# A change to a kernel

A Trainium2 kernel in Tile. Each change is traced through the code before it is run; then its result is given, and at the end why.

## The inputs

From the reference program:

~~~python
D_MODEL = 1024
BATCH = 1
SEQ = 1024
DEPTH = 1
EXPAND = 2
D_MIX = EXPAND * D_MODEL
HEAD_DIM = 64
D_SSD = D_MIX // 2
D_SB = D_MIX - D_SSD
N_SSD_HEADS = D_SSD // HEAD_DIM
N_SB_HEADS = D_SB // HEAD_DIM
SSD_GROUPS = 2
SSD_STATE = 128
CONV_WIDTH = 4
D_CONV = D_SSD + 2 * SSD_GROUPS * SSD_STATE
SSD_CHUNK = 128
SB_BLOCK = 128
D_FF = -(-8 * D_MODEL // (3 * 256)) * 256
N_MOD = 6
EPS = 1e-6
IN_SPLITS = [int(s) for s in np.cumsum([D_SSD, D_CONV, N_SSD_HEADS, D_SB, D_SB])]
D_IN_PROJ = IN_SPLITS[-1] + D_SB
kernel_name = "hymba_ssd_stickbreaking_adaln_block"
_drawn_inputs = setup_inputs
def setup_inputs(seed: int = 0) -> dict:
    key = jax.random.key(seed)
    ks = jax.random.split(key, 24)
    f32 = jnp.float32
    nrm = lambda k, shape, s: jax.random.normal(k, shape, f32) * s
    dt0 = jnp.exp(jax.random.uniform(ks[8], (DEPTH, N_SSD_HEADS), f32,
                                     float(np.log(1e-3)), float(np.log(1e-1))))
    dt_bias = dt0 + jnp.log(-jnp.expm1(-dt0))
    return {
        "x": nrm(ks[0], (BATCH, SEQ, D_MODEL), 1.0),
        "c": nrm(ks[1], (BATCH, D_MODEL), 1.0),
        "w_ada": nrm(ks[2], (DEPTH, D_MODEL, N_MOD * D_MODEL), 0.5 * D_MODEL ** -0.5),
        "b_ada": nrm(ks[3], (DEPTH, N_MOD * D_MODEL), 0.01),
        "norm1_w": 1.0 + nrm(ks[4], (DEPTH, D_MODEL), 0.02),
        "w_in": nrm(ks[5], (DEPTH, D_MODEL, D_IN_PROJ), D_MODEL ** -0.5),
        "conv_w": nrm(ks[6], (DEPTH, CONV_WIDTH, D_CONV), CONV_WIDTH ** -0.5),
        "conv_b": nrm(ks[7], (DEPTH, D_CONV), 0.01),
        "dt_bias": dt_bias,
        "a_log": jnp.log(jax.random.uniform(ks[9], (DEPTH, N_SSD_HEADS), f32, 1.0, 16.0)),
        "d_skip": 1.0 + nrm(ks[10], (DEPTH, N_SSD_HEADS), 0.02),
        "ssd_norm_w": 1.0 + nrm(ks[11], (DEPTH, D_SSD), 0.02),
        "q_norm_w": 1.0 + nrm(ks[12], (DEPTH, HEAD_DIM), 0.02),
        "k_norm_w": 1.0 + nrm(ks[13], (DEPTH, HEAD_DIM), 0.02),
        "w_out": nrm(ks[14], (DEPTH, D_MIX, D_MODEL), D_MIX ** -0.5),
        "norm2_w": 1.0 + nrm(ks[15], (DEPTH, D_MODEL), 0.02),
        "w_gate": nrm(ks[16], (DEPTH, D_MODEL, D_FF), D_MODEL ** -0.5),
        "w_up": nrm(ks[17], (DEPTH, D_MODEL, D_FF), D_MODEL ** -0.5),
        "w_down": nrm(ks[18], (DEPTH, D_FF, D_MODEL), D_FF ** -0.5),
    }
def setup_inputs(seed=0):
    import zlib
    import numpy as np
    out = dict(_drawn_inputs(seed))
    spreads = {}
    factors = {'b_ada': 4.602,
     'norm1_w': 8.0,
     'conv_b': 47.218,
     'd_skip': 64.0,
     'ssd_norm_w': 24.376,
     'q_norm_w': 8.0,
     'k_norm_w': 8.0,
     'norm2_w': 8.0}
    for name, (base, spread) in spreads.items():
        noise = np.random.default_rng([zlib.crc32(name.encode()), seed]).standard_normal(out[name].shape)
        drawn = base * np.exp(spread * noise) if base else spread * noise
        out[name] = __import__('jax').numpy.asarray(drawn.astype(out[name].dtype))
    for name, factor in factors.items():
        out[name] = (out[name] * factor).astype(out[name].dtype)
    return out
~~~

## The kernel

This version passes the check below. Parts that the changes do not touch are left out, as marked.

~~~python
from contextlib import ExitStack
import concourse.bass as bass
import concourse.tile as tile
from concourse import mybir
from concourse.masks import make_identity
F32 = mybir.dt.float32
F32R = mybir.dt.float32r
I32 = mybir.dt.int32
AF = mybir.ActivationFunctionType
ALU = mybir.AluOpType
PSUM = bass.MemoryType.PSUM
DRAM = bass.MemoryType.DRAM
P = 128
S = 1024
D = 1024
KT = D // P
TB = S // P
H = 16
HD = 64
NG = 2
DFF = 2816
NFF = DFF // P
EPS = 1e-6
RSQRT_MAGIC = 1597463007.0
def build(tc, t, dbg=None, stop=None):
    nc = tc.nc
    dbg = dbg or {}
    dma = nc.sync.dma_start
    st = ExitStack()
    def mm(out, lhsT, rhs, start, stop):
        nc.tensor.matmul(out, lhsT, rhs, start=start, stop=stop)
    def mm3(out, sh, sl, mh, ml, start, stop):
        mm(out, sh, mh, start, False)
        mm(out, sh, ml, False, False)
        mm(out, sl, mh, False, stop)
    def f32(ap):
        return ap.bitcast(F32)
    def lo_of(lo, src, hi):
        nc.vector.tensor_tensor(out=lo, in0=src, in1=f32(hi), op=ALU.subtract)
    x_d = t["x"][0]
    w_ada = t["w_ada"][0]
    w_in = t["w_in"][0]
    w_out = t["w_out"][0]
    w_gate, w_up, w_down = t["w_gate"][0], t["w_up"][0], t["w_down"][0]
    def kview(w, c0, n):
        return w[:, c0:c0 + n].rearrange("(k p) c -> p k c", p=P)
    const = st.enter_context(tc.tile_pool(name="const", bufs=1))
    dram = st.enter_context(tc.tile_pool(name="dram", bufs=1, space=DRAM))
    xbc_s = dram.tile([NG, 6, P, S], F32, name="xbc_s")
    csT_s = dram.tile([P, P], F32, name="csT_s")
    yssd_s = dram.tile([TB, P, KT, P], F32, name="yssd_s")
    ysb_s = dram.tile([TB, 2, 2, HD, KT, P], F32, name="ysb_s")
    ident = const.tile([P, P], F32, name="ident")
    make_identity(nc, ident)
    ones = const.tile([P, P], F32, name="ones")
    nc.gpsimd.memset(ones, 1.0)
    tri = const.tile([P, P], F32, name="tri")
    nc.gpsimd.affine_select(out=tri, in_=ones, compare_op=ALU.is_ge, fill=0.0, base=0,
                            pattern=[[1, P]], channel_multiplier=-1)
    sfx = const.tile([P, P], F32, name="sfx")
    nc.gpsimd.affine_select(out=sfx, in_=ones, compare_op=ALU.is_ge, fill=0.0, base=-1,
                            pattern=[[-1, P]], channel_multiplier=1)
    cols0 = const.tile([P, 80], F32, name="cols0")
    cols1 = const.tile([P, 62], F32, name="cols1")
    badaT = cols0[:, 8:56]
    n1T, n2T, ssdnT = cols0[:, 56:64], cols0[:, 64:72], cols0[:, 72:80]
    convw, convb = cols1[:, 0:48], cols1[:, 48:60]
    qnw, knw = cols1[:, 60:61], cols1[:, 61:62]
    cond = const.tile([P, KT], F32, name="cond")
    modT = const.tile([P, 16], F32, name="modT")
    sc2 = const.tile([P, KT], F32, name="sc2")
    yssq = const.tile([P, NG * TB], F32, name="yssq")
    sh2 = modT[:, 0:8]
    tiny = st.enter_context(tc.tile_pool(name="tiny", bufs=2))
    def rsqrt(n, src, scale, tag):
        v = tiny.tile([P, n], F32, tag=tag + "v", name="rs_v")
        y = tiny.tile([P, n], F32, tag=tag + "y", name="rs_y")
        u = tiny.tile([P, n], F32, tag=tag + "u", name="rs_u")
        nc.vector.tensor_scalar(out=v, in0=src, scalar1=scale, scalar2=EPS, op0=ALU.mult, op1=ALU.add)
        nc.vector.tensor_scalar(out=y.bitcast(I32), in0=v.bitcast(I32), scalar1=-0.5,
                                scalar2=RSQRT_MAGIC, op0=ALU.mult, op1=ALU.add)
        for _ in range(3):
            nc.vector.tensor_tensor(out=u, in0=y, in1=y, op=ALU.mult)
            nc.vector.scalar_tensor_tensor(out=u, in0=u, scalar=-0.5, in1=v, op0=ALU.mult, op1=ALU.mult)
            nc.vector.scalar_tensor_tensor(out=y, in0=u, scalar=1.5, in1=y, op0=ALU.add, op1=ALU.mult)
        return y
    def ada_acc(pool, j, acctag, accbufs, rawtag, rawbufs, rawpool=None):
        c0 = 2 * D + 512 * j
        acc = pool.tile([P, 512], F32, tag=acctag, bufs=accbufs, name="acc")
        for k in range(KT):
            raw = (rawpool or pool).tile([P, 512], F32, tag=rawtag, bufs=rawbufs, name="adaraw")
            dma(out=raw, in_=w_ada[k * P:(k + 1) * P, c0:c0 + 512])
            if k == 0:
                nc.vector.tensor_scalar(out=acc, in0=raw, scalar1=cond[:, 0:1], scalar2=None, op0=ALU.mult)
            else:
                nc.vector.scalar_tensor_tensor(out=acc, in0=raw, scalar=cond[:, k:k + 1], in1=acc,
                                               op0=ALU.mult, op1=ALU.add)
        return acc
    def ada_rows(acc, gate, j, ps):
        mm(ps, ones, acc, True, True)
        g = gate[:, j * 512:(j + 1) * 512]
        nc.vector.tensor_tensor(out=g, in0=g, in1=ps, op=ALU.add)
    apool = st.enter_context(tc.tile_pool(name="apool", bufs=16))
    def page(name):
        return apool.tile([P, S], F32R, tag="page", name=name)
# ... lines 106 to 109 left out
    psz = ssd.enter_context(tc.tile_pool(name="psz", bufs=2, space=PSUM))
    pss = ssd.enter_context(tc.tile_pool(name="pss", bufs=2, space=PSUM))
    xwp = xw.enter_context(tc.tile_pool(name="xwp", bufs=3, side="right"))
    psx = xw.enter_context(tc.tile_pool(name="psx", bufs=2, space=PSUM, side="right"))
    xw_tiles = {}
    pcount = [0]
    def ps(name, tag=None):
        pcount[0] += 1
        return pss.tile([P, 512], F32, tag=tag or "ab"[pcount[0] & 1], name=name)
    def load_x_weights(g, b, compute=True):
        fb = [4 * g, 4 * g + 1, 4 * g + 2, 4 * g + 3, 8 + g, 10 + g][b]
        c0 = D + fb * P
        raw = xwp.tile([P, KT, P], F32, tag="xraw", bufs=2, name="xraw")
        hi = xwp.tile([P, KT, P], F32R, tag="xhi", name="xhi")
        lo = xwp.tile([P, KT, P], F32R, tag="xlo", name="xlo")
        dma(out=raw, in_=kview(w_in, c0, P))
        xw_tiles[g, b] = (hi, lo, fb)
        def split():
            for k2 in range(0, KT, 4):
                s = slice(k2, k2 + 4)
                nc.scalar.copy(hi[:, s], raw[:, s])
                lo_of(lo[:, s], raw[:, s], hi[:, s])
# ... lines 132 to 134 left out
    with tc.tile_pool(name="start", bufs=1) as sp:
        rows0 = sp.tile([80, P], F32, name="rows0")
# ... lines 137 to 141 left out
        xt = [sp.tile([P, D], F32, name=f"xt{i}") for i in range(TB)]
# ... lines 143 to 145 left out
        for j in range(4):
            rs = []
            for k4 in range(0, KT, 4):
                r = sp.tile([P, 4, 2, 256], F32, tag="ada_raw", bufs=5, name="ada_raw")
# ... lines 150 to 155 left out
        rows1 = sp.tile([62, P], F32, name="rows1")
# ... lines 157 to 168 left out
        ssq = sp.tile([P, TB], F32, name="ssq")
        for i in range(0, TB, 4):
            for ii in range(i, i + 4):
                junk = sp.tile([P, D], F32, tag="junk", name="junk")
# ... lines 173 to 179 left out
        for j in range(4):
            pc = ps("pc")[:, 0:4]
            acc = sp.tile([P, 512], F32, tag="acc", bufs=2, name="acc")
# ... lines 183 to 188 left out
            shc = sp.tile([P, 2], F32, tag="shc", bufs=4, name="shc")
            scc = sp.tile([P, 2], F32, tag="scc", bufs=4, name="scc")
# ... lines 191 to 194 left out
            for kk in range(2):
                k = 2 * j + kk
                for half in range(2):
                    pt = ps("pt")
# ... lines 199 to 202 left out
                    hf = sp.tile([P, 512], F32, tag="hf", bufs=3, name="hf")
# ... lines 204 to 212 left out
    def x_matmuls(g, bs):
        res = {}
        for b in bs:
            for half in range(2):
                if len(bs) > 1 and b == bs[1]:
                    res[b, half] = psz.tile([P, 512], F32, tag="pz", name="pz")
                else:
                    res[b, half] = psx.tile([P, 512], F32, tag="px", name="px")
        def one(b, half, k):
            hi, lo, _ = xw_tiles[g, b]
            s = slice(half * 512, half * 512 + 512)
            mm3(res[b, half], hi[:, k], lo[:, k], hh[k][:, s], hl[k][:, s], k == 0, k == KT - 1)
# ... lines 225 to 234 left out
    def x_block(g, bs):
        res = x_matmuls(g, bs)
        for b in bs:
            fb = xw_tiles[g, b][2]
            u = xwp.tile([P, S + 3], F32, tag="xu", bufs=2, name="xu")
# ... lines 240 to 242 left out
            v = xwp.tile([P, S], F32, tag="xv", bufs=2, name="xv")
# ... lines 244 to 248 left out
            sg = xwp.tile([P, S], F32, tag="xsg", bufs=1, name="xsg")
# ... lines 250 to 253 left out
    zp = ssd.enter_context(tc.tile_pool(name="zp", bufs=1))
    dtp = ssd.enter_context(tc.tile_pool(name="dtp", bufs=1))
    dtx = ExitStack()
    dtt = dtx.enter_context(tc.tile_pool(name="dtt", bufs=1))
    CH = TB * H
    dtw = dtt.tile([P, KT, H], F32, name="dtw")
    dma(out=dtw, in_=kview(w_in, 2560, H))
    dtw2 = dtt.tile([P, KT, 2 * H], F32R, name="dtw2")
    nc.scalar.copy(dtw2[:, :, 0:H], dtw)
    lo_of(dtw2[:, :, H:], dtw, dtw2[:, :, 0:H])
    dtu = dtt.tile([2 * H, S], F32, name="dtu")
# ... lines 265 to 271 left out
    sel = dtt.tile([2 * H, H], F32, name="sel")
# ... lines 273 to 276 left out
    bc16 = dtp.tile([P, 3, H], F32, name="bc16")
# ... lines 278 to 280 left out
    def pos_exp(out, x, n, tag):
        a = dtt.tile([P, n], F32, tag="pe_a", name="pe_a")
        nc.scalar.activation(out, x, AF.Sigmoid)
        nc.scalar.activation(a, x, AF.Sigmoid, scale=-1.0)
        nc.vector.reciprocal(a, a)
        nc.vector.tensor_tensor(out=out, in0=out, in1=a, op=ALU.mult)
    av = dtt.tile([P, H], F32, name="av")
    pos_exp(av, bc16[:, 1], H, "a")
    dtv = dtp.tile([P, CH], F32, name="dtv")
    dd = dtt.tile([P, CH], F32, name="dd")
# ... lines 291 to 293 left out
    ab = dtt.tile([P, CH], F32, name="ab")
    nc.vector.scalar_tensor_tensor(out=ab, in0=dd, scalar=-1.0, in1=dd, op0=ALU.mult, op1=ALU.min)
    ee = dtt.tile([P, CH], F32, name="ee")
    pos_exp(ee, ab, CH, "e")
    ts_ = dtt.tile([P, CH], F32, name="ts_")
# ... lines 299 to 301 left out
    s2 = dtt.tile([P, CH], F32, name="s2")
# ... lines 303 to 309 left out
    adt = dtt.tile([P, CH], F32, name="adt")
# ... lines 311 to 315 left out
    cs = dtp.tile([P, CH], F32, name="cs")
    nc.vector.tensor_copy(cs, pcs[:, 0:CH])
    ex3 = dtp.tile([P, 3 * CH], F32, name="ex3")
# ... lines 319 to 322 left out
    csT = dtt.tile([P, CH], F32, name="csT")
# ... lines 324 to 328 left out
    def ada_cols(j, acc, pc):
        for i in range(4):
            mm(pc[:, i:i + 1], acc[:, i * P:(i + 1) * P], ones[:, 0:1], True, True)
        nc.vector.tensor_tensor(out=modT[:, 4 * j - 8:4 * j - 4], in0=pc[:, 0:4],
                                in1=badaT[:, 16 + 4 * j:20 + 4 * j], op=ALU.add)
# ... lines 334 to 346 left out
    sq = ssd.enter_context(tc.tile_pool(name="sq", bufs=2, reuse_waits="tile"))
    def load_z_weights(g):
        res = []
        for k in range(KT):
            raw = zp.tile([P, 512], F32, tag="zraw", bufs=3, name="zraw")
            w = zp.tile([P, 2, 512], F32R, tag="zw", bufs=8, name="zw")
            dma(out=raw, in_=w_in[k * P:(k + 1) * P, g * 512:(g + 1) * 512])
            nc.scalar.copy(w[:, 0], raw)
            lo_of(w[:, 1], raw, w[:, 0])
            res.append(w)
        return res
    def h8(ap):
        return ap.rearrange("p (h d) -> p h d", d=HD)
    def hb(col):
        return col.unsqueeze(2).to_broadcast([P, 8, HD])
    def ssd_front(g, c, prev):
        hc = slice(c * H + g * 8, c * H + g * 8 + 8)
        xc = sq.tile([P, 6, P], F32, tag="xc", bufs=2, name="xc")
        dma(out=xc, in_=xbc_s[g, :, :, c * P:(c + 1) * P].rearrange("b p t -> p b t"))
        BT, CT = xc[:, 4], xc[:, 5]
        pt = ps("pt", "a")
        nc.tensor.transpose(out=pt[:, 0:P], in_=BT, identity=ident)
        mm(pt[:, P:2 * P], BT, CT, True, True)
        btok = sq.tile([P, P], F32, tag="btok", name="btok")
        nc.scalar.copy(btok, pt[:, 0:P])
        scT = sq.tile([P, P], F32, tag="scT", name="scT")
# ... lines 373 to 376 left out
        xdt = sq.tile([P, 512], F32, tag="xdt", name="xdt")
        nc.vector.tensor_tensor(out=h8(xdt), in0=h8(px), in1=hb(dtv[:, hc]), op=ALU.mult)
        yy = sq.tile([P, 512], F32, tag="yy", bufs=4, name="yy")
        nc.vector.tensor_tensor(out=h8(yy), in0=h8(px), in1=hb(dskip[:, g * 8:g * 8 + 8]), op=ALU.mult)
        if c + 1 < TB:
            xdd = sq.tile([P, 512], F32, tag="xdd", bufs=1, name="xdd")
            nc.vector.tensor_tensor(out=h8(xdd), in0=h8(xdt), in1=hb(edec[:, hc]), op=ALU.mult)
        if prev is not None:
            pyo = ps("pyo", "b")
            mm(pyo, CT, prev, True, True)
            yo = sq.tile([P, 512], F32, tag="yo", bufs=1, name="yo")
# ... lines 388 to 390 left out
        if c + 1 < TB:
            pst = ps("pst", "b")
            mm(pst, btok, xdd, True, True)
            new = sq.tile([P, 512], F32, tag="state", name="state")
# ... lines 395 to 400 left out
    def ssd_diag(g, c, scT, xdt, yy):
        pyd = ps("pyd", "b")
        for q in range(2):
            seg = sq.tile([P, 4, P], F32, tag="seg", bufs=3, name="seg")
# ... lines 405 to 415 left out
    def ssd_gate(g, c, zw, yy):
        tok = slice(c * P, (c + 1) * P)
        pz = psz.tile([P, 512], F32, tag="pz", name="pz")
        for k in range(KT):
            mm3(pz, hh[k][:, tok], hl[k][:, tok], zw[k][:, 0], zw[k][:, 1], k == 0, k == KT - 1)
        sz = sq.tile([P, 512], F32, tag="sz", bufs=2, name="sz")
        nc.scalar.activation(sz, pz, AF.Sigmoid)
        nc.vector.tensor_tensor(out=sz, in0=sz, in1=pz, op=ALU.mult)
        nc.vector.tensor_tensor(out=yy, in0=yy, in1=sz, op=ALU.mult)
        nc.scalar.activation(sz, yy, AF.Square, accum_out=yssq[:, g * TB + c:g * TB + c + 1])
        pyt = ps("pyt", "a")
        for i in range(4):
            nc.tensor.transpose(out=pyt[:, i * P:(i + 1) * P], in_=yy[:, i * P:(i + 1) * P], identity=ident)
        yt = sq.tile([P, 4, P], F32, tag="yt", bufs=1, name="yt")
        nc.scalar.copy(yt.rearrange("p a b -> p (a b)"), pyt)
        dma(out=yssd_s[c, :, 4 * g:4 * g + 4], in_=yt)
    def ssd_group(g):
        zw = load_z_weights(g)
        prev = None
        for c in range(0, TB, SC):
            part = []
            for cc in range(c, c + SC):
                part.append(ssd_front(g, cc, prev))
                prev = part[-1][3]
            for n, (scT, xdt, yy, _) in enumerate(part):
                ssd_diag(g, c + n, scT, xdt, yy)
            for n, (scT, xdt, yy, _) in enumerate(part):
                ssd_gate(g, c + n, zw, yy)
    SC = 1
# ... lines 445 to 451 left out
    xw.close()
    aw = ExitStack()
    apw = aw.enter_context(tc.tile_pool(name="apw", bufs=1, side="right"))
    psp = aw.enter_context(tc.tile_pool(name="psp", bufs=2, side="right", space=PSUM))
    NP = H // 2
    HP = 0
    NQS = 4
    w_pages, kp_t, qs_t, v_t = {}, {}, {}, {}
    def qkv_weights(p):
        for k in range(KT):
            raw = apw.tile([P, 3, P], F32, tag="wraw", bufs=3, name="wraw")
            w = apw.tile([P, 2, 3 * P], F32R, tag="wp", bufs=9, name="wp")
            src = w_in[k * P:(k + 1) * P, 2576:5648].rearrange("p (a c) -> p a c", c=D)[:, :, p * P:(p + 1) * P]
            dma(out=raw, in_=src)
            rf = raw.rearrange("p a c -> p (a c)")
            nc.gpsimd.tensor_scalar(out=w[:, 0], in0=rf, scalar1=1.0, scalar2=0.0, op0=ALU.mult, op1=ALU.add)
            lo_of(w[:, 1], rf, w[:, 0])
            w_pages[p, k] = w
    qkv_weights(0)
    ssd_group(1)
    if "yssd" in dbg:
# ... lines 473 to 475 left out
    if stop == "yssd":
        aw.close(); st.close(); return
    at = ExitStack()
    def apool_(name, bufs=1, **kw):
        return at.enter_context(tc.tile_pool(name=name, bufs=bufs, reuse_waits="tile", **kw))
    apq, ap1, ap2 = apool_("apq"), apool_("ap1"), apool_("ap2", 2)
    psq = apool_("psq", 1, space=PSUM)
    psl = apool_("psl", 2, space=PSUM)
    pst_ = apool_("pst", 2, space=PSUM)
    psa = apool_("psa", 1, space=PSUM)
    qs_tiles = [apq.tile([P, 2, 2, 256], F32R, name=f"qs{i}") for i in range(NQS)]
    for q in qs_tiles:
        nc.gpsimd.memset(f32(q)[64:128, 0, 1], 0.0)
        nc.gpsimd.memset(f32(q)[0:64, 1, 1], 0.0)
    idz = ap1.tile([P, S], F32, name="idz")
    nc.gpsimd.memset(idz[:, 0:S - P], 0.0)
    nc.gpsimd.tensor_copy(idz[:, S - P:], ident)
    def qkv(p, u, early):
        hp = (lambda: tc.high_priority(offset=early)) if early else ExitStack
        if u == 0:
            for hd in range(2):
                kp_t[p, hd] = apq.tile([P, S], F32R, tag="kp", bufs=4, name="kp")
        if True:
            raw = apw.tile([P, 2, 384], F32, tag="qkraw", bufs=4, name="qkraw")
            vt = apq.tile([P, 2, 2, P], F32R, tag="vt", bufs=8, name="vt")
            v_t[p, u] = vt
            def proj(pp, t2, k):
                tok = slice((2 * u + t2) * P, (2 * u + t2 + 1) * P)
                w = w_pages[p, k]
                mm3(pp[:, 0:384], hh[k][:, tok], hl[k][:, tok], w[:, 0], w[:, 1], k == 0, k == KT - 1)
            pps = []
            for t2 in range(2):
                pps.append(psp.tile([P, 512], F32, tag="pp", name="pp"))
                if u < 3:
                    for k in range(KT):
                        proj(pps[t2], t2, k)
            if u == 3:
                for k in range(KT):
                    for t2 in range(2):
                        proj(pps[t2], t2, k)
            for t2 in range(2):
                with hp():
                    nc.scalar.copy(raw[:, t2], pps[t2][:, 0:384])
            with hp():
                rv = raw[:, :, 256:384].rearrange("p t (h d) -> p t h d", d=HD)
                for t2 in range(2):
                    nc.gpsimd.tensor_scalar(out=vt[:, t2, :, 0:HD], in0=rv[:, t2], scalar1=1.0, scalar2=0.0,
                                            op0=ALU.mult, op1=ALU.add)
                    nc.vector.tensor_tensor(out=vt[:, t2, :, HD:], in0=rv[:, t2], in1=f32(vt)[:, t2, :, 0:HD],
                                            op=ALU.subtract)
                r4 = raw[:, :, 0:256].rearrange("p t (a d) -> p t a d", d=HD)
                sqv = apw.tile([P, 2, 4, HD], F32, tag="sqv", bufs=1, name="sqv")
                nc.scalar.activation(sqv.rearrange("p t a d -> p t (a d)"), raw[:, :, 0:256], AF.Square)
                red = tiny.tile([P, 8], F32, tag="qkred", name="qkred")
                nc.vector.tensor_reduce(out=red, in_=sqv.rearrange("p t a d -> p (t a) d"), op=ALU.add,
                                        axis=mybir.AxisListType.X)
                r = rsqrt(8, red, 1.0 / HD, "qk").rearrange("p (t a) -> p t a", a=4)
                for t2 in range(2):
                    nc.vector.tensor_tensor(out=r4[:, t2], in0=r4[:, t2],
                                            in1=r[:, t2].unsqueeze(2).to_broadcast([P, 4, HD]), op=ALU.mult)
            pq = psq.tile([P, 512], F32, tag="pq", name="pq")
            qs = qs_tiles[(4 * p + u) % NQS]
            qs_t[p, u] = qs
            tok = slice(u * 256, u * 256 + 256)
            with hp():
                for i in range(2):
                    for t2 in range(2):
                        nc.tensor.transpose(out=pq[:, (2 * i + t2) * P:(2 * i + t2 + 1) * P],
                                            in_=raw[:, t2, i * P:(i + 1) * P], identity=ident)
                for hd in range(2):
                    own = slice(hd * HD, hd * HD + HD)
                    oth = slice(HD - hd * HD, 2 * HD - hd * HD)
                    kp = kp_t[p, hd]
                    nc.scalar.activation(qs[own, hd, 0], pq[own, 0:256], AF.Copy, scale=qnw[own])
                    nc.scalar.activation(kp[own, tok], pq[own, 256:512], AF.Copy, scale=knw[own])
                    nc.scalar.activation(qs[oth, hd, 0], pq[own, 0:256], AF.Copy, scale=qnw[own])
                    nc.vector.scalar_tensor_tensor(out=qs[own, hd, 1], in0=pq[own, 0:256], scalar=qnw[own],
                                                   in1=f32(qs)[own, hd, 0], op0=ALU.mult, op1=ALU.subtract)
                    nc.vector.scalar_tensor_tensor(out=kp[oth, tok], in0=pq[own, 256:512], scalar=knw[own],
                                                   in1=f32(kp)[own, tok], op0=ALU.mult, op1=ALU.subtract)
    def chunks(n):
        if n <= 512:
            return [(0, n)]
        a = (n // 2 + P - 1) // P * P
        return [(a, n), (0, a)]
    def attention(p, i):
        if True:
            for hd in range(2):
                kp = kp_t[p, hd]
                ws = []
                for qb in (2 * i, 2 * i + 1):
                    n = (qb + 1) * P
                    be = ap2.tile([P, S], F32, tag="be", bufs=4, name="be")
                    pr = ap2.tile([P, S + 4], F32, tag="pr", bufs=3, name="pr")
                    qc = slice((qb & 1) * P, (qb & 1) * P + P)
                    for c0, c1 in chunks(n):
                        pl = psl.tile([P, 512], F32, tag="pl", name="pl")
                        mm(pl[:, 0:c1 - c0], qs_t[p, i][:, hd, 0, qc], kp[:, c0:c1], True, False)
                        mm(pl[:, 0:c1 - c0], qs_t[p, i][:, hd, 1, qc], kp[:, c0:c1], False, True)
                        nc.scalar.activation(pr[:, c0:c1], pl[:, 0:c1 - c0], AF.Sigmoid, scale=-1.0)
                        nc.scalar.activation(be[:, c0:c1], pl[:, 0:c1 - c0], AF.Sigmoid)
                    nc.gpsimd.tensor_scalar(out=pr[:, n:n + 1], in0=pr[:, n - 1:n], scalar1=0.0, scalar2=0.0,
                                            op0=ALU.mult, op1=ALU.add)
                    rev = pr[:, 0:n][:, ::-1]
                    nc.vector.tensor_tensor_scan(out=rev, data0=rev, data1=idz[:, S - n:][:, ::-1], initial=0.0,
                                                 op0=ALU.mult, op1=ALU.max)
                    nc.vector.tensor_tensor(out=be[:, 0:n], in0=be[:, 0:n], in1=pr[:, 1:n + 1], op=ALU.mult)
                    ws.append(be)
                wts = []
                for jp in range(i + 1):
                    pt = pst_.tile([P, 512], F32, tag="pt", name="ptw")
                    for j2 in range(2):
                        js = slice((2 * jp + j2) * P, (2 * jp + j2 + 1) * P)
                        if jp < i or j2 == 0:
                            nc.tensor.transpose(out=pt[:, j2 * 256:j2 * 256 + P], in_=ws[0][:, js], identity=ident)
                            nc.tensor.transpose(out=pt[:, j2 * 256 + P:j2 * 256 + 256], in_=ws[1][:, js], identity=ident)
                        else:
                            nc.tensor.transpose(out=pt[:, 256:384], in_=ws[1][:, js], identity=ident)
                    m = 512 if jp < i else 384
                    wh = ap2.tile([P, 512], F32R, tag="wth", bufs=3, name="wth")
                    wl = ap2.tile([P, 512], F32R, tag="wtl", bufs=3, name="wtl")
                    nc.scalar.copy(wh[:, 0:m], pt[:, 0:m])
                    lo_of(wl[:, 0:m], pt[:, 0:m], wh[:, 0:m])
                    wts.append((wh, wl))
                pa = psa.tile([P, 512], F32, tag="pa", name="pa")
                for j in range(2 * i + 2):
                    sv = v_t[p, j // 2][:, j & 1, hd]
                    wh, wl = wts[j // 2]
                    if j < 2 * i + 1:
                        o, c = pa[:, 0:256], slice((j & 1) * 256, (j & 1) * 256 + 256)
                    else:
                        o, c = pa[:, P:256], slice(256, 384)
                    mm(o, sv, wh[:, c], j == 0, False)
                    mm(o, sv, wl[:, c], False, j == 2 * i + 1)
                yt = ap2.tile([P, 2, P], F32, tag="yth", bufs=2, name="yth")
                nc.scalar.copy(yt.rearrange("p a b -> p (a b)"), pa[:, 0:256])
                dma(out=ysb_s[2 * i:2 * i + 2, hd].rearrange("t v d k c -> (v d) t k c")[:, :, p], in_=yt)
    for u in range(4):
        qkv(0, u, 0)
    for p in range(NP - 1):
        qkv_weights(p + 1)
        for i in range(4):
            p0 = tc.cur_priority
            attention(p, i)
            qkv(p + 1, i, HP * (tc.cur_priority - p0))
    aw.close()
    ou = ExitStack()
    op1 = ou.enter_context(tc.tile_pool(name="op1", bufs=2, side="right"))
    pso = ou.enter_context(tc.tile_pool(name="pso", bufs=2, side="right", space=PSUM))
    for i in range(4):
        attention(NP - 1, i)
    if "ysb" in dbg:
        dma(out=dbg["ysb"], in_=ysb_s)
    if stop == "ysb":
        at.close(); ou.close(); st.close(); return
    def out_weights(part, ct, k, w):
        raw = op1.tile([P, 512], F32, tag="oraw", bufs=3, name="oraw")
        dma(out=raw, in_=w_out[part * D + k * P:part * D + (k + 1) * P, ct * 512:ct * 512 + 512])
        if part == 0:
            nc.scalar.activation(w[:, 0:512], raw, AF.Copy, scale=ssdnT[:, k:k + 1])
            nc.vector.scalar_tensor_tensor(out=w[:, 512:], in0=raw, scalar=ssdnT[:, k:k + 1],
                                           in1=f32(w)[:, 0:512], op0=ALU.mult, op1=ALU.subtract)
        else:
            nc.scalar.copy(w[:, 0:512], raw)
            lo_of(w[:, 512:], raw, w[:, 0:512])
        return w
    def y_tiles():
        raw = op1.tile([P, KT, P], F32, tag="yraw", bufs=2, name="yraw")
        hi = op1.tile([P, KT, P], F32R, tag="yhi", name="yhi")
        lo = op1.tile([P, KT, P], F32R, tag="ylo", name="ylo")
        return raw, hi, lo
    def out_mm(hi, lo, w, ct, ks=range(KT)):
        po = pso.tile([P, 512], F32, tag="po", name="po")
        for k in ks:
            mm3(po, hi[:, k], lo[:, k], w[ct, k][:, 0:512], w[ct, k][:, 512:], k == ks[0], k == ks[-1])
        return po
    x1 = [None] * TB
    wa = {}
    def out_a(ct):
        for i in range(TB):
            raw, hi, lo = y_tiles()
            dma(out=raw, in_=yssd_s[i])
            nc.scalar.copy(hi, raw)
            lo_of(lo, raw, hi)
            if ct == 0:
                x1[i] = apool.tile([P, D], F32, tag="page", name="x1")
            xo = x1[i][:, ct * 512:ct * 512 + 512]
            nc.scalar.activation(xo, out_mm(hi, lo, wa, ct, range(0, 4)), AF.Copy, scale=yr[:, i:i + 1])
            nc.vector.scalar_tensor_tensor(out=xo, in0=out_mm(hi, lo, wa, ct, range(4, 8)),
                                           scalar=yr[:, TB + i:TB + i + 1], in1=xo, op0=ALU.mult, op1=ALU.add)
# ... lines 666 to 670 left out
    pg2 = st.enter_context(tc.tile_pool(name="pg2", bufs=8))
    def page2(name):
        return pg2.tile([P, S], F32R, tag="page2", name=name)
# ... lines 674 to 676 left out
    psr = st.enter_context(tc.tile_pool(name="psr", bufs=2, space=PSUM))
    psg = st.enter_context(tc.tile_pool(name="psg", bufs=4, space=PSUM))
    ou2 = ExitStack()
    opp = ou2.enter_context(tc.tile_pool(name="opp", bufs=1))
    g1b = opp.tile([P, D], F32, name="g1b")
    dma(out=g1b, in_=t["b_ada"][:, 2 * D:3 * D].broadcast_to([P, D]))
    wb = {}
    for ct in range(2):
        for k in range(KT):
            wb[ct, k] = out_weights(1, ct, k, opp.tile([P, S], F32R, name=f"wb{ct}{k}"))
    for j in range(2):
        acc = ada_acc(opp, j, "xt", 1, "oraw", 3, op1)
        ada_rows(acc, g1b, j, psr.tile([P, 512], F32, tag="pr", name="pc2"))
    h2h = [page(f"h2h{k}") for k in range(KT)]
    h2l = [page2(f"h2l{k}") for k in range(KT)]
    for i in range(TB):
        raw, hi, lo = y_tiles()
        rb = op1.tile([P, KT, P], F32, tag="yraw", bufs=2, name="rb")
        xt = opp.tile([P, D], F32, tag="xt", bufs=1, name="xt2")
        for hd in range(2):
# ... lines 697 to 709 left out
        tok = slice(i * P, (i + 1) * P)
        h = opp.tile([P, D], F32, tag="hn", bufs=1, name="hn")
        ssq = tiny.tile([P, 1], F32, tag="n2ssq", name="n2ssq")
# ... lines 713 to 715 left out
        for k4 in range(0, KT, 4):
            pt = psr.tile([P, 512], F32, tag="pr", name="pt2")
            for k in range(k4, k4 + 4):
                nc.tensor.transpose(out=pt[:, (k - k4) * P:(k - k4 + 1) * P], in_=h[:, k * P:(k + 1) * P], identity=ident)
            for k in range(k4, k4 + 4):
                hf = opp.tile([P, P], F32, tag="hf2", bufs=2, name="hf2")
# ... lines 722 to 728 left out
    pso = ff2.enter_context(tc.tile_pool(name="psd", bufs=2, space=PSUM, side="right"))
    fp2 = ff2.enter_context(tc.tile_pool(name="fp2", bufs=2, reuse_waits="tile"))
    g2b = fp2.tile([P, D], F32, bufs=1, name="g2b")
    dma(out=g2b, in_=t["b_ada"][:, 5 * D:6 * D].broadcast_to([P, D]))
    a_t = {}
    def gate_up(f):
        hi = fp2.tile([P, KT, 2, P], F32R, tag="ghi", name="ghi")
        lo = fp2.tile([P, KT, 2, P], F32R, tag="glo", name="glo")
        for k4 in range(0, KT, 4):
            raw = fp2.tile([P, 4, 2, P], F32, tag="graw", bufs=2, name="graw")
# ... lines 739 to 743 left out
        for half in range(2):
            s = slice(half * 512, half * 512 + 512)
            pg = psg.tile([P, 512], F32, tag="gu", name="pg")
            pu = psg.tile([P, 512], F32, tag="gu", name="pu")
# ... lines 748 to 750 left out
            sg = fp2.tile([P, 512], F32, tag="sg", bufs=2, name="sg")
# ... lines 752 to 754 left out
            ah = fp2.tile([P, 512], F32R, tag="ah", bufs=9, name="ah")
            al = fp2.tile([P, 512], F32R, tag="al", bufs=9, name="al")
# ... lines 757 to 759 left out
    def down(fs, last):
        for ct in range(2):
            cs_ = slice(ct * 512, ct * 512 + 512)
            wd = []
            for f in fs:
                raw = fp2.tile([P, 512], F32, tag="draw", bufs=2, name="draw")
                w = fp2.tile([P, 2, 512], F32R, tag="dw", bufs=5, name="dw")
# ... lines 767 to 771 left out
            for i in range(TB):
                po = pso.tile([P, 512], F32, tag="po", name="pdn")
# ... lines 774 to 781 left out
    for fs in groups:
        for f in fs:
            gate_up(f)
            if f < 2:
                acc = ada_acc(fp2, 6 + f, "sg", 2, "draw", 2)
                ada_rows(acc, g2b, f, pso.tile([P, 512], F32, tag="po", name="pc3"))
# ... lines 788 to 790 left out
_INS = ["x", "c", "w_ada", "b_ada", "norm1_w", "w_in", "conv_w", "conv_b", "dt_bias", "a_log", "d_skip",
        "ssd_norm_w", "q_norm_w", "k_norm_w", "w_out", "norm2_w", "w_gate", "w_up", "w_down"]
def kernel(**inputs):
# ... lines 794 to 798 left out
    for name in _INS:
        a = np.ascontiguousarray(inputs[name])
        arrays[f"in_{name}_dram"] = a
        t[name] = nc.dram_tensor(f"in_{name}_dram", a.shape, mybir.dt.from_np(a.dtype), kind="ExternalInput").ap()
    t["out"] = nc.dram_tensor("out_0_dram", (1, S, D), F32, kind="ExternalOutput").ap()
# ... lines 804 to 808 left out
~~~

## The check

Each version is built for the chip and then run in the instruction-level simulator with its race detector on. The run must end, and the outputs must be finite and agree with the reference within bounds. A version can fail by a data race, a semaphore race, a deadlock, NaN or inf, wrong values, a read of memory that it has not written, or a refusal by the build. The simulator fills memory that was never written with NaN and refuses most reads of bytes that still belong to an earlier tile. Tile gives a tile its slot at its first write; tiles of one tag take their slots in the order in which the code first writes them, while other ready work may be reordered; a deadlock over slots is found when the kernel is built.

## Change 1, to the kernel above

~~~diff
--- before.py
+++ after.py
@@ -27,8 +27,18 @@
     dbg = dbg or {}
     dma = nc.sync.dma_start
     st = ExitStack()
+    chain = {"on": False, "last": None}
+    def link(inst):
+        if chain["on"]:
+            if chain["last"] is not None:
+                tc.add_manual_dep(inst.ins, chain["last"].ins.name,
+                                  mybir.DependencyInfo(mybir.DependencyClass.NoSync, mybir.DependencyReason.DATA),
+                                  reason="issue order")
+            chain["last"] = inst
     def mm(out, lhsT, rhs, start, stop):
-        nc.tensor.matmul(out, lhsT, rhs, start=start, stop=stop)
+        link(nc.tensor.matmul(out, lhsT, rhs, start=start, stop=stop))
+    def tr(out, in_):
+        link(nc.tensor.transpose(out=out, in_=in_, identity=ident))
     def mm3(out, sh, sl, mh, ml, start, stop):
         mm(out, sh, mh, start, False)
         mm(out, sh, ml, False, False)
@@ -454,7 +464,7 @@
     apw = aw.enter_context(tc.tile_pool(name="apw", bufs=1, side="right"))
     psp = aw.enter_context(tc.tile_pool(name="psp", bufs=2, side="right", space=PSUM))
     NP = H // 2
-    HP = 0
+    SLOT0, FL, LEADL, FT, LAGA, LAGQ = 100, 0.5, 0.0, 0.6, 400, 0.1
     NQS = 4
     w_pages, kp_t, qs_t, v_t = {}, {}, {}, {}
     def qkv_weights(p):
@@ -487,143 +497,169 @@
     for q in qs_tiles:
         nc.gpsimd.memset(f32(q)[64:128, 0, 1], 0.0)
         nc.gpsimd.memset(f32(q)[0:64, 1, 1], 0.0)
+    pr_tiles = [ap1.tile([P, S + 4], F32, name=f"pr{i}") for i in range(3)]
+    for q in pr_tiles:
+        nc.gpsimd.memset(q[:, S:S + 1], 0.0)
     idz = ap1.tile([P, S], F32, name="idz")
     nc.gpsimd.memset(idz[:, 0:S - P], 0.0)
     nc.gpsimd.tensor_copy(idz[:, S - P:], ident)
-    def qkv(p, u, early):
-        hp = (lambda: tc.high_priority(offset=early)) if early else ExitStack
+    def qkv_unit(p, u):
         if u == 0:
             for hd in range(2):
                 kp_t[p, hd] = apq.tile([P, S], F32R, tag="kp", bufs=4, name="kp")
-        if True:
-            raw = apw.tile([P, 2, 384], F32, tag="qkraw", bufs=4, name="qkraw")
-            vt = apq.tile([P, 2, 2, P], F32R, tag="vt", bufs=8, name="vt")
-            v_t[p, u] = vt
-            def proj(pp, t2, k):
-                tok = slice((2 * u + t2) * P, (2 * u + t2 + 1) * P)
+        raw = apw.tile([P, 2, 384], F32, tag="qkraw", bufs=4, name="qkraw")
+        vt = apq.tile([P, 2, 2, P], F32R, tag="vt", bufs=8, name="vt")
+        v_t[p, u] = vt
+        for t2 in range(2):
+            pp = psp.tile([P, 512], F32, tag="pp", name="pp")
+            tok = slice((2 * u + t2) * P, (2 * u + t2 + 1) * P)
+            for k in range(KT):
                 w = w_pages[p, k]
                 mm3(pp[:, 0:384], hh[k][:, tok], hl[k][:, tok], w[:, 0], w[:, 1], k == 0, k == KT - 1)
-            pps = []
+                if k < KT - 1:
+                    yield
+            nc.scalar.copy(raw[:, t2], pp[:, 0:384])
+            rv = raw[:, t2, 256:384].rearrange("p (h d) -> p h d", d=HD)
+            nc.gpsimd.tensor_scalar(out=vt[:, t2, :, 0:HD], in0=rv, scalar1=1.0, scalar2=0.0,
+                                    op0=ALU.mult, op1=ALU.add)
+            nc.vector.tensor_tensor(out=vt[:, t2, :, HD:], in0=rv, in1=f32(vt)[:, t2, :, 0:HD], op=ALU.subtract)
+            if t2 == 0:
+                yield
+        r4 = raw[:, :, 0:256].rearrange("p t (a d) -> p t a d", d=HD)
+        sqv = apw.tile([P, 2, 4, HD], F32, tag="sqv", bufs=1, name="sqv")
+        nc.scalar.activation(sqv.rearrange("p t a d -> p t (a d)"), raw[:, :, 0:256], AF.Square)
+        red = tiny.tile([P, 8], F32, tag="qkred", name="qkred")
+        nc.vector.tensor_reduce(out=red, in_=sqv.rearrange("p t a d -> p (t a) d"), op=ALU.add,
+                                axis=mybir.AxisListType.X)
+        r = rsqrt(8, red, 1.0 / HD, "qk").rearrange("p (t a) -> p t a", a=4)
+        for t2 in range(2):
+            nc.vector.tensor_tensor(out=r4[:, t2], in0=r4[:, t2],
+                                    in1=r[:, t2].unsqueeze(2).to_broadcast([P, 4, HD]), op=ALU.mult)
+        yield
+        pq = psq.tile([P, 512], F32, tag="pq", name="pq")
+        qs = qs_tiles[(4 * p + u) % NQS]
+        qs_t[p, u] = qs
+        tok = slice(u * 256, u * 256 + 256)
+        for i in range(2):
             for t2 in range(2):
-                pps.append(psp.tile([P, 512], F32, tag="pp", name="pp"))
-                if u < 3:
-                    for k in range(KT):
-                        proj(pps[t2], t2, k)
-            if u == 3:
-                for k in range(KT):
-                    for t2 in range(2):
-                        proj(pps[t2], t2, k)
-            for t2 in range(2):
-                with hp():
-                    nc.scalar.copy(raw[:, t2], pps[t2][:, 0:384])
-            with hp():
-                rv = raw[:, :, 256:384].rearrange("p t (h d) -> p t h d", d=HD)
-                for t2 in range(2):
-                    nc.gpsimd.tensor_scalar(out=vt[:, t2, :, 0:HD], in0=rv[:, t2], scalar1=1.0, scalar2=0.0,
-                                            op0=ALU.mult, op1=ALU.add)
-                    nc.vector.tensor_tensor(out=vt[:, t2, :, HD:], in0=rv[:, t2], in1=f32(vt)[:, t2, :, 0:HD],
-                                            op=ALU.subtract)
-                r4 = raw[:, :, 0:256].rearrange("p t (a d) -> p t a d", d=HD)
-                sqv = apw.tile([P, 2, 4, HD], F32, tag="sqv", bufs=1, name="sqv")
-                nc.scalar.activation(sqv.rearrange("p t a d -> p t (a d)"), raw[:, :, 0:256], AF.Square)
-                red = tiny.tile([P, 8], F32, tag="qkred", name="qkred")
-                nc.vector.tensor_reduce(out=red, in_=sqv.rearrange("p t a d -> p (t a) d"), op=ALU.add,
-                                        axis=mybir.AxisListType.X)
-                r = rsqrt(8, red, 1.0 / HD, "qk").rearrange("p (t a) -> p t a", a=4)
-                for t2 in range(2):
-                    nc.vector.tensor_tensor(out=r4[:, t2], in0=r4[:, t2],
-                                            in1=r[:, t2].unsqueeze(2).to_broadcast([P, 4, HD]), op=ALU.mult)
-            pq = psq.tile([P, 512], F32, tag="pq", name="pq")
-            qs = qs_tiles[(4 * p + u) % NQS]
-            qs_t[p, u] = qs
-            tok = slice(u * 256, u * 256 + 256)
-            with hp():
-                for i in range(2):
-                    for t2 in range(2):
-                        nc.tensor.transpose(out=pq[:, (2 * i + t2) * P:(2 * i + t2 + 1) * P],
-                                            in_=raw[:, t2, i * P:(i + 1) * P], identity=ident)
-                for hd in range(2):
-                    own = slice(hd * HD, hd * HD + HD)
-                    oth = slice(HD - hd * HD, 2 * HD - hd * HD)
-                    kp = kp_t[p, hd]
-                    nc.scalar.activation(qs[own, hd, 0], pq[own, 0:256], AF.Copy, scale=qnw[own])
-                    nc.scalar.activation(kp[own, tok], pq[own, 256:512], AF.Copy, scale=knw[own])
-                    nc.scalar.activation(qs[oth, hd, 0], pq[own, 0:256], AF.Copy, scale=qnw[own])
-                    nc.vector.scalar_tensor_tensor(out=qs[own, hd, 1], in0=pq[own, 0:256], scalar=qnw[own],
-                                                   in1=f32(qs)[own, hd, 0], op0=ALU.mult, op1=ALU.subtract)
-                    nc.vector.scalar_tensor_tensor(out=kp[oth, tok], in0=pq[own, 256:512], scalar=knw[own],
-                                                   in1=f32(kp)[own, tok], op0=ALU.mult, op1=ALU.subtract)
+                tr(pq[:, (2 * i + t2) * P:(2 * i + t2 + 1) * P], raw[:, t2, i * P:(i + 1) * P])
+        for hd in range(2):
+            own = slice(hd * HD, hd * HD + HD)
+            oth = slice(HD - hd * HD, 2 * HD - hd * HD)
+            kp = kp_t[p, hd]
+            nc.scalar.activation(qs[own, hd, 0], pq[own, 0:256], AF.Copy, scale=qnw[own])
+            nc.scalar.activation(kp[own, tok], pq[own, 256:512], AF.Copy, scale=knw[own])
+            nc.scalar.activation(qs[oth, hd, 0], pq[own, 0:256], AF.Copy, scale=qnw[own])
+            nc.vector.scalar_tensor_tensor(out=qs[own, hd, 1], in0=pq[own, 0:256], scalar=qnw[own],
+                                           in1=f32(qs)[own, hd, 0], op0=ALU.mult, op1=ALU.subtract)
+            nc.vector.scalar_tensor_tensor(out=kp[oth, tok], in0=pq[own, 256:512], scalar=knw[own],
+                                           in1=f32(kp)[own, tok], op0=ALU.mult, op1=ALU.subtract)
     def chunks(n):
         if n <= 512:
             return [(0, n)]
         a = (n // 2 + P - 1) // P * P
         return [(a, n), (0, a)]
-    def attention(p, i):
-        if True:
-            for hd in range(2):
-                kp = kp_t[p, hd]
-                ws = []
-                for qb in (2 * i, 2 * i + 1):
-                    n = (qb + 1) * P
-                    be = ap2.tile([P, S], F32, tag="be", bufs=4, name="be")
-                    pr = ap2.tile([P, S + 4], F32, tag="pr", bufs=3, name="pr")
-                    qc = slice((qb & 1) * P, (qb & 1) * P + P)
-                    for c0, c1 in chunks(n):
-                        pl = psl.tile([P, 512], F32, tag="pl", name="pl")
-                        mm(pl[:, 0:c1 - c0], qs_t[p, i][:, hd, 0, qc], kp[:, c0:c1], True, False)
-                        mm(pl[:, 0:c1 - c0], qs_t[p, i][:, hd, 1, qc], kp[:, c0:c1], False, True)
-                        nc.scalar.activation(pr[:, c0:c1], pl[:, 0:c1 - c0], AF.Sigmoid, scale=-1.0)
-                        nc.scalar.activation(be[:, c0:c1], pl[:, 0:c1 - c0], AF.Sigmoid)
-                    nc.gpsimd.tensor_scalar(out=pr[:, n:n + 1], in0=pr[:, n - 1:n], scalar1=0.0, scalar2=0.0,
-                                            op0=ALU.mult, op1=ALU.add)
-                    rev = pr[:, 0:n][:, ::-1]
-                    nc.vector.tensor_tensor_scan(out=rev, data0=rev, data1=idz[:, S - n:][:, ::-1], initial=0.0,
-                                                 op0=ALU.mult, op1=ALU.max)
-                    nc.vector.tensor_tensor(out=be[:, 0:n], in0=be[:, 0:n], in1=pr[:, 1:n + 1], op=ALU.mult)
-                    ws.append(be)
-                wts = []
-                for jp in range(i + 1):
-                    pt = pst_.tile([P, 512], F32, tag="pt", name="ptw")
-                    for j2 in range(2):
-                        js = slice((2 * jp + j2) * P, (2 * jp + j2 + 1) * P)
-                        if jp < i or j2 == 0:
-                            nc.tensor.transpose(out=pt[:, j2 * 256:j2 * 256 + P], in_=ws[0][:, js], identity=ident)
-                            nc.tensor.transpose(out=pt[:, j2 * 256 + P:j2 * 256 + 256], in_=ws[1][:, js], identity=ident)
-                        else:
-                            nc.tensor.transpose(out=pt[:, 256:384], in_=ws[1][:, js], identity=ident)
-                    m = 512 if jp < i else 384
-                    wh = ap2.tile([P, 512], F32R, tag="wth", bufs=3, name="wth")
-                    wl = ap2.tile([P, 512], F32R, tag="wtl", bufs=3, name="wtl")
-                    nc.scalar.copy(wh[:, 0:m], pt[:, 0:m])
-                    lo_of(wl[:, 0:m], pt[:, 0:m], wh[:, 0:m])
-                    wts.append((wh, wl))
-                pa = psa.tile([P, 512], F32, tag="pa", name="pa")
-                for j in range(2 * i + 2):
-                    sv = v_t[p, j // 2][:, j & 1, hd]
-                    wh, wl = wts[j // 2]
-                    if j < 2 * i + 1:
-                        o, c = pa[:, 0:256], slice((j & 1) * 256, (j & 1) * 256 + 256)
-                    else:
-                        o, c = pa[:, P:256], slice(256, 384)
-                    mm(o, sv, wh[:, c], j == 0, False)
-                    mm(o, sv, wl[:, c], False, j == 2 * i + 1)
+    pr_n = [0]
+    class Step:
+        def __init__(self, p, i, hd):
+            self.p, self.i, self.hd, self.ws, self.wts, self.pa = p, i, hd, [], [], None
+            self.parts = [(qb, c) for qb in (2 * i, 2 * i + 1) for c in chunks((qb + 1) * P)]
+        def logits(self, m):
+            p, i, hd = self.p, self.i, self.hd
+            qb, (c0, c1) = self.parts[m]
+            kp, n = kp_t[p, hd], (qb + 1) * P
+            if m == 0 or self.parts[m - 1][0] != qb:
+                self.be = ap2.tile([P, S], F32, tag="be", bufs=4, name="be")
+                self.pr = pr_tiles[pr_n[0] % len(pr_tiles)][:, S - n:]
+                pr_n[0] += 1
+            be, pr = self.be, self.pr
+            qc = slice((qb & 1) * P, (qb & 1) * P + P)
+            pl = psl.tile([P, 512], F32, tag="pl", name="pl")
+            for h in range(2):
+                mm(pl[:, 0:c1 - c0], qs_t[p, i][:, hd, h, qc], kp[:, c0:c1], h == 0, h == 1)
+            nc.scalar.activation(pr[:, c0:c1], pl[:, 0:c1 - c0], AF.Sigmoid, scale=-1.0)
+            nc.scalar.activation(be[:, c0:c1], pl[:, 0:c1 - c0], AF.Sigmoid)
+            if m + 1 == len(self.parts) or self.parts[m + 1][0] != qb:
+                rev = pr[:, 0:n][:, ::-1]
+                nc.vector.tensor_tensor_scan(out=rev, data0=rev, data1=idz[:, S - n:][:, ::-1], initial=0.0,
+                                             op0=ALU.mult, op1=ALU.max)
+                nc.vector.tensor_tensor(out=be[:, 0:n], in0=be[:, 0:n], in1=pr[:, 1:n + 1], op=ALU.mult)
+                self.ws.append(be)
+        def turn(self, jp):
+            i, ws = self.i, self.ws
+            pt = pst_.tile([P, 512], F32, tag="pt", name="ptw")
+            for j2 in range(2):
+                js = slice((2 * jp + j2) * P, (2 * jp + j2 + 1) * P)
+                if jp < i or j2 == 0:
+                    tr(pt[:, j2 * 256:j2 * 256 + P], ws[0][:, js])
+                    tr(pt[:, j2 * 256 + P:j2 * 256 + 256], ws[1][:, js])
+                else:
+                    tr(pt[:, 256:384], ws[1][:, js])
+            m = 512 if jp < i else 384
+            wh = ap2.tile([P, 512], F32R, tag="wth", bufs=3, name="wth")
+            wl = ap2.tile([P, 512], F32R, tag="wtl", bufs=3, name="wtl")
+            nc.scalar.copy(wh[:, 0:m], pt[:, 0:m])
+            lo_of(wl[:, 0:m], pt[:, 0:m], wh[:, 0:m])
+            self.wts.append((wh, wl))
+        def sums(self, jp):
+            p, i, hd = self.p, self.i, self.hd
+            if jp == 0:
+                self.pa = psa.tile([P, 512], F32, tag="pa", name="pa")
+            pa = self.pa
+            wh, wl = self.wts[jp]
+            for j in (2 * jp, 2 * jp + 1):
+                sv = v_t[p, j // 2][:, j & 1, hd]
+                if j < 2 * i + 1:
+                    o, c = pa[:, 0:256], slice((j & 1) * 256, (j & 1) * 256 + 256)
+                else:
+                    o, c = pa[:, P:256], slice(256, 384)
+                mm(o, sv, wh[:, c], j == 0, False)
+                mm(o, sv, wl[:, c], False, j == 2 * i + 1)
+            if jp == i:
                 yt = ap2.tile([P, 2, P], F32, tag="yth", bufs=2, name="yth")
                 nc.scalar.copy(yt.rearrange("p a b -> p (a b)"), pa[:, 0:256])
                 dma(out=ysb_s[2 * i:2 * i + 2, hd].rearrange("t v d k c -> (v d) t k c")[:, :, p], in_=yt)
+    steps = [(i, hd) for i in range(4) for hd in range(2)]
+    size = {i: 256 * (4 * i + 3) // 2 + SLOT0 for i in range(4)}
+    total = sum(size[i] for i, hd in steps)
+    def attention_atoms(p):
+        res, t0 = [], float(p)
+        for i, hd in steps:
+            d = size[i] / total
+            s = Step(p, i, hd)
+            for m in range(len(s.parts)):
+                res.append((t0 + FL * d * m / len(s.parts) - LEADL * d, lambda s=s, m=m: s.logits(m)))
+            for jp in range(i + 1):
+                at0 = t0 + d + FT * d * jp / (i + 1)
+                res.append((at0, lambda s=s, jp=jp: s.turn(jp)))
+                res.append((at0 + LAGA / total, lambda s=s, jp=jp: s.sums(jp)))
+            t0 += d
+        return res
+    def unit_atoms(p, u):
+        g = qkv_unit(p, u)
+        d = 0.25 / 16
+        res = [(p - 1 + 0.25 * u + d * n, lambda: next(g, None)) for n in range(16)]
+        res.append((p - 1 + 0.25 * (u + 1) + LAGQ, lambda: next(g, None)))
+        return res
     for u in range(4):
-        qkv(0, u, 0)
+        for _ in qkv_unit(0, u):
+            pass
+    atoms = []
     for p in range(NP - 1):
-        qkv_weights(p + 1)
-        for i in range(4):
-            p0 = tc.cur_priority
-            attention(p, i)
-            qkv(p + 1, i, HP * (tc.cur_priority - p0))
+        atoms.append((p - 0.001, lambda p=p: qkv_weights(p + 1)))
+        atoms += attention_atoms(p)
+        for u in range(4):
+            atoms += unit_atoms(p + 1, u)
+    chain["on"] = True
+    for _, what in sorted(atoms, key=lambda a: a[0]):
+        what()
+    chain["on"] = False
     aw.close()
     ou = ExitStack()
     op1 = ou.enter_context(tc.tile_pool(name="op1", bufs=2, side="right"))
     pso = ou.enter_context(tc.tile_pool(name="pso", bufs=2, side="right", space=PSUM))
-    for i in range(4):
-        attention(NP - 1, i)
+    for _, what in sorted(attention_atoms(NP - 1), key=lambda a: a[0]):
+        what()
     if "ysb" in dbg:
         dma(out=dbg["ysb"], in_=ysb_s)
     if stop == "ysb":
~~~

### Trace

1. The hunks, in order.
 - `link`/`chain`/`tr`: while `chain["on"]`, each `mm` and `tr` gets a NoSync edge to the one traced before it.
 - Constants: `HP` goes; `SLOT0, FL, LEADL, FT, LAGA, LAGQ` arrive.
 - `pr` becomes three fixed tiles `pr_tiles` in `ap1`, with column S zeroed; tag "pr" of `ap2` and the gpsimd zeroing go.
 - `qkv` becomes the generator `qkv_unit` (tags qkraw, vt, sqv, pp, pq, kp; `qs_tiles`).
 - `attention` becomes `Step` with `logits`, `turn`, `sums` (tags be, pl, pt, wth, wtl, pa, yth).
 - The driver sorts timed atoms of all pairs p = 0..6 with the chain on; pair 7's attention runs afterwards with the chain off.

2. Does the link itself order PE work? `tc.add_manual_dep(inst.ins, chain["last"].ins.name, ...)` joins each tensor instruction to the previous one, with reason "issue order". With the chain on, PE order is therefore the traced order; other engines stay free.

3. Is the zero past the end of `pr` right? For n = 128 the view is `pr_tiles[..][:, 896:]`; the activation writes view columns 0..127, which are tile columns 896..1023. View column n is tile column 1024, zeroed by `nc.gpsimd.memset(q[:, S:S+1], 0.0)`. For n = 1024 the view starts at 0 and column n is again 1024. No write reaches column 1024. The product reads `pr[:, 1:n+1]`, all written. Closed. The three tiles have the same size as the three former slots, so space does not grow.

4. Generator count. For t2 = 0: seven yields at k = 0..6, then k = 7, the copy and one yield, 8 in all. For t2 = 1: seven yields, then the norm and a yield, giving 16. `range(16)` resumes reach that last yield, and the 17th atom does the `pq` part and ends in `next(g, None)`. `g` is local to each `unit_atoms` call, so the lambdas hold the right generator. Pair 0 is run by a full `for _ in`. Closed.

5. Time table. `size` is 484, 996, 1508, 2020 (384, 896, 1408, 1920 plus 100). Their sum is 5008, so `total` = 10016. The widths d are 0.0483, 0.0994, 0.1506, 0.2017. Step starts within a pair: 0, .0483, .0966, .1961, .2955, .4461, .5966, .7983, end 1.0. `LAGA / total` = .0399.

6. Is a fixed `qs_tiles` entry overwritten before its last reader? Entry u is rewritten for pair p+1 at p + .25(u+1) + .1: .35, .60, .85, 1.10. The last logits of pair p for i = 0..3 lie below .0966, .2955, .53 and .91. The new values' readers start at 1.0, 1.0966, 1.2955 and 1.5966. Every old read is traced earlier and every new read later. Closed. The `kp` columns that logits of i need come from units 0..i, by the same times.

7. Weights and values. `qkv_weights(p+1)` is traced at p - .001; the last projection of pair p is at p - 1 + .75 + 15 x .0156 = p - .0156, earlier, so the 9 `wp` slots are freed by earlier reads. `vt` has 8 slots: pair p+2's unit 0 first writes at p + 1 + 7 x .0156 = p + 1.109, while the last read of `v_t[p, 0]` is in `sums` jp = 0 of step (3,1), at p + 1.040. Closed.

8. `be`, 4 slots, at the pair boundary. Step (3,1) of pair p holds two until its turn jp = 3, at p + 1 + .6 x .2017 x 3/4 = p + 1.0908. Step (0,0) of p+1 takes two at 1.0; its turn at 1.0483 precedes the logits of (0,1), since the tie keeps list order. Slots come from a free pool, so (0,1) can take the two just freed, and (1,0) at 1.0966 comes after 1.0908. Four suffice.

9. `wth`/`wtl`, 3 slots, same stretch. Turns of (3,1): 1.0, 1.0303, 1.0605, 1.0908; sums: 1.0399, 1.0702, 1.1004, 1.1307. Turns of (0,0) and (0,1): 1.0483, 1.0966; sums: 1.0882, 1.1365. Live counts run 1, 2, 1, 2, 3, 2, 1, 2, 3, 2 and down. The maximum is 3, exactly fitting.

10. `pa` on the same table. The pool is `psa = apool_("psa", 1, space=PSUM)` and the tile `psa.tile([P, 512], F32, tag="pa", name="pa")`, so one slot. Formerly each step did all of its sums and its copy before the next step. Now a step holds `pa` from `sums(0)` to the copy under `if jp == i`.
 - First trips, pair 0: (0,0) sums at .0882; (0,1) at .1365. Each finishes in one atom. Fine.
 - Middle: (2,1) sums run from .5966 + .0399 = .6365 to about .697; (3,0) starts at .7983 + .0399 = .8382. No overlap.
 - Last step of pair 0, (3,1): sums at 1.0399, 1.0702, 1.1004, 1.1307; the copy follows 1.1307.
 - First step of pair 1, (0,0): sums at 1.0483 + .0399 = 1.0882, between jp = 1 and jp = 2 of the former.
 So is the slot free when (0,0) opens its `pa`? It still belongs to (3,1), which has written jp = 0 and 1 and needs jp = 2 and 3 and its copy before release.

11. Can the scheduler step around this? The first matmul of (0,0)'s `sums` waits for the release of (3,1)'s `pa`. That release needs `nc.scalar.copy(yt..., pa[:, 0:256])` of (3,1), which needs its jp = 2 and 3 matmuls. Those are traced after the blocked matmul, and the chain is on for atoms of pairs 0..6, so `link` puts them behind it. The cycle is: (0,0) `mm` -> slot -> copy -> (3,1) jp = 3 `mm` -> chain -> (0,0) `mm`. No other slot exists: the pools psq 1, psl 2, pst 2, psa 1, psp 2 already fill the 8 banks the Trainium skill's PSUM page gives. Margins are .012 and .042, far beyond float noise.

12. Remaining places. `pl` and `pt` are opened and drained within an atom. `pq` is likewise filled and read in one atom. `pp` alternates two banks, each copied out at its k = 7, before the second following tile. The new operands are ordinary: the fixed `pr` tiles are SBUF fp32 on ACT and DVE, and the gpsimd write touches SBUF only. No second fault is seen there.

13. Weighing. Values, `qs` rotation, `be` and `wth` hold. The single `pa` slot with a forced tensor order closes a cycle at the boundary from pair 0 to pair 1 on every schedule, and it is met when slots are allotted at build. The forecast is a deadlock.

Verdict before the run: it deadlocks (chance of passing: 4 in 100).

### Result

The version deadlocked.

~~~text
DeadlockException: Deadlock detected!
Tile wp_5255 (needed by I-5257, InstTensorScalarPtr from kernel.py::477) is waiting for a slot of tag 'wp' (without tag= or offset=, a tile's tag is its name) of pool 'apw' (bufs=9); all of that tag's slots are held by wp_4384, wp_4389, wp_4394, wp_4399, wp_4404, wp_4409, wp_4414, wp_4419, wp_5250.
Tile wraw_5269 (needed by I-5271, InstDMACopy from kernel.py::475) is waiting for a slot of tag 'wraw' (without tag= or offset=, a tile's tag is its name) of pool 'apw' (bufs=3); all of that tag's slots are held by wraw_5254, wraw_5259, wraw_5264.
Tile pa_4522 (needed by I-4523, InstMatmult from kernel.py::39) is waiting for a slot of tag 'pa' (without tag= or offset=, a tile's tag is its name) of pool 'psa' (bufs=1); all of that tag's slots are held by pa_4471.
If the tiles on a line above must be live at the same time, raise bufs= for their tag or give some of them another tag.
  line 840, in kernel: with tile.TileContext(nc) as tc:
~~~

## Trying a fix

Steps 10 and 11 found this fault: pa_4471 is the slot still held by (3,1), pa_4522 the tile of (0,0) in the next pair. The wp_5255 and wraw_5269 lines follow from the stalled chain. The repair tried here is to end (3,1)'s sums first.

~~~diff
--- before.py
+++ after.py
@@ -465,5 +465,5 @@
     psp = aw.enter_context(tc.tile_pool(name="psp", bufs=2, side="right", space=PSUM))
     NP = H // 2
-    SLOT0, FL, LEADL, FT, LAGA, LAGQ = 100, 0.5, 0.0, 0.6, 400, 0.1
+    SLOT0, FL, LEADL, FT, LAGA, LAGQ = 100, 0.5, 0.0, 0.3, 250, 0.1
     NQS = 4
     w_pages, kp_t, qs_t, v_t = {}, {}, {}, {}
~~~

With FT at 0.3, the last turn of (3,1) falls at 1.0454, before (0,0)'s turn at 1.0483. With LAGA at 250, their sums fall at 1.0703 and 1.0733, so pa suffices. FT alone would ask for four wth tiles at 1.0483; the shorter lag keeps the count at three. The be and vt readers only move earlier. The margin of .0029 is small but far above rounding. A later fault hidden behind this deadlock remains the main risk. Chance of passing: 77 in 100.

The patched version passed the check.

The run confirms that the build now orders the instructions and that the values agree; the patched version was not run on a chip. It cures the fault by moving the sums, with the chain and interleaving kept. It gives up half the spread of the turns and part of the lag before the sums. `FT` at 0.3 was not run with `LAGA` left at 400, so the need for the shorter lag is not proven: there the last sums of (3,1) would fall at 1.0853, still before those of (0,0) at 1.0882, and a fourth `wth` tile would be first written by a ScalarE copy, which is outside the chain. The margin rests on constants; nothing printed enforces it.

## Why change 1 failed

The rule is that a single-slot tile may be opened only after its former holder's last use, and a forced issue order must keep that order too. It comes from the code: `psa` has one slot and `link` fixes the tensor order. Before the change, `attention` traced each step's sums and copy before the next step, and no chain held the owed matmuls back.

On a chip. The build stops while the instructions are being ordered, so no program exists and nothing reaches a chip.

The trace in hindsight. Steps 10 and 11 decided it, and they hold: the overlap at the pair boundary is the one that the runs bear out. The deadlock shows that the scheduler cannot step around the chain. The patched version passes with the `qs_tiles` times of step 6 unchanged; the slot counts of steps 8 and 9 were run only with its earlier turns and sums, so at the old constants they stay untested. Step 11's remark that the pools fill eight banks supposes earlier PSUM pools closed, likely in left-out lines; the finding does not need it, because `psa` has one slot. The trace named no second fault, and the patched run showed none.

To carry over. When a change interleaves steps by computed times and chains the tensor instructions in that order, list the open-to-release interval of every single-slot accumulator, also across the boundary between two outer iterations. An overlap there closes a cycle when a chained instruction that the release of the earlier tile needs is placed after the chained first write of the next tile.
